# A change to a kernel

A Trainium2 kernel in Tile. Each change is traced through the code before it is run; then its result is given, and at the end why.

## The inputs

From the reference program:

~~~python
D_MODEL = 1024
BATCH = 1
SEQ = 1024
DEPTH = 1
DEC_BATCH = 8
DEC_SEQ = 1
PAST_LEN = 8192
PAGE_SIZE = 128
GROUP_W = D_MODEL // 4
N_PROJ = 9 * GROUP_W
CONV_A_WIDTH = 31
HEAD_DIM = 64
N_HEADS_B = GROUP_W // HEAD_DIM
DIL_CONFIGS = ((128, 1), (512, 4), (2048, 16))
MAX_WINDOW = max(w for w, _ in DIL_CONFIGS)
Q_BLOCK = 128
ATTN_SCALE = 1.0 / math.sqrt(HEAD_DIM)
CONV_C_WIDTH = 3
POOL_WINDOWS = (2, 4, 8, 16)
POOL_GROUP = GROUP_W // len(POOL_WINDOWS)
POOL_STATE = max(POOL_WINDOWS) - 1
FF_DIM = -(-8 * D_MODEL // (3 * 256)) * 256
EPS = 1e-6
NEG = -1e30
kernel_name = "hybrid_conformer_dilattn_shortconv_pool_step"
_first_inputs = setup_inputs
_narrow_inputs = setup_inputs
~~~

The reference program's inputs, by name, type and shape:

~~~text
x_prompt: float32 [1, 1024, 1024]
x_sample: float32 [8, 1, 1024]
cache_win_k: float32 [1, 8, 2048, 4, 64]
cache_win_v: float32 [1, 8, 2048, 4, 64]
state_conv_a: float32 [1, 8, 30, 256]
state_conv_c: float32 [1, 8, 2, 256]
state_pool: float32 [1, 8, 15, 256]
w_in: float32 [1, 1024, 2304]
conv_a_w: float32 [1, 31, 256]
conv_a_b: float32 [1, 256]
ln_a_g: float32 [1, 256]
ln_a_b: float32 [1, 256]
conv_c_w: float32 [1, 3, 256]
pool_w: float32 [1, 4, 64, 64]
pool_scale: float32 [1, 256]
w_out: float32 [1, 1024, 1024]
norm1_g: float32 [1, 1024]
norm2_g: float32 [1, 1024]
w_gu: float32 [1, 1024, 5632]
w_down: float32 [1, 2816, 1024]
final_g: float32 [1024]
~~~

## The kernel

This version passes the check below. Parts that the changes do not touch are left out, as marked.

~~~python
import numpy as np
import concourse.bass as bass
import concourse.tile as tile
import concourse.bacc as _bacc
import concourse.bass_utils as _bu
from concourse import mybir
F32 = mybir.dt.float32
F32R = mybir.dt.float32r
I32 = mybir.dt.int32
AF = mybir.ActivationFunctionType
ALU = mybir.AluOpType
AX = mybir.AxisListType
PSUM = bass.MemoryType.PSUM
DRAM = bass.MemoryType.DRAM
MUL, ADD, SUB, MAX = ALU.mult, ALU.add, ALU.subtract, ALU.max
D = 1024
NS = 8
T = D + NS
# ... lines 19 to 22 left out
MO = (0, 256, 512, 772)
# ... lines 24 to 31 left out
NG, GW, NT, NA, NW, NR = 17, 1064, 8, 7, 10, 2
# ... lines 33 to 75 left out
    def add(self, prio, name, it):
        self.streams.append([prio, name, it, None])
# ... lines 78 to 161 left out
class Slots:
    clock = 0
    def __init__(self, pool, tag, n, shape):
        self.pool, self.tag, self.shape = pool, tag, shape
# ... lines 166 to 169 left out
    def alloc(self, dt=F32, shape=None):
        i = self.free.pop(0)
        self.cnt += 1
        t = self.pool.tile(list(shape or self.shape), dt, tag=f"{self.tag}{i}", name=f"{self.tag}{i}_{self.cnt}")
# ... lines 174 to 176 left out
    def rel(self, *ts):
        for t in ts:
            i, _ = self.own.pop(id(t))
            self.free.append(i)
            Slots.clock += 1
            self.when[i] = Slots.clock
# ... lines 183 to 188 left out
    def add(self, aps):
        self.all += aps
        self.n += len(aps)
# ... lines 192 to 195 left out
    def rel(self, *ts):
        for t in ts:
            self.all.append(self.own.pop(id(t)))
class Multi:
    def __init__(self, *kinds):
        self.kinds, self.tag, self.of = kinds, kinds[0][0].tag, {}
# ... lines 202 to 211 left out
        self.of[id(t)] = k, t
        return t
    def rel(self, *ts):
        for t in ts:
            k, _ = self.of.pop(id(t))
            k.rel(t)
# ... lines 218 to 226 left out
    def rel(self, *ts):
        for t in ts:
            (self.a if id(t) in self.a.own else self.b).rel(t)
def get(slots, **kw):
    if not slots.free:
        def cond():
            return bool(slots.free)
        cond.why = slots.tag
        while not slots.free:
            yield cond
    return slots.alloc(**kw)
def wait(cond):
    if not cond():
        yield cond
# ... lines 241 to 245 left out
def cols(c, pre=0):
    return slice(pre + CO[c], pre + CO[c] + CN[c])
def emit(nc, I, O, pools):
    PLACE.clear()
    S = Sched()
    cp, sb, ps, dr = pools
    G = Slots(sb, "g", NG, [128, GW])
# ... lines 253 to 262 left out
    flags = set()
    def has(*f):
        return lambda: all(x in flags for x in f)
    class Gate:
        tag = "g"
        alloc, rel = G.alloc, G.rel
        @property
        def free(self):
            return G.free if "ea" in flags else []
# ... lines 272 to 286 left out
    def act(out, in_, func, **kw):
        c = (0.0525 if psum(in_) else 0.0945) + nfree(out) / 1200 + 0.093 * len(aps(kw.get("accum_out"), kw.get("bias"), kw.get("scale")))
        return Op("act", c, aps(in_, kw.get("bias"), kw.get("scale")), aps(out, kw.get("accum_out")),
                  lambda: AE.activation(out, in_, func, **kw))
# ... lines 291 to 295 left out
    def tt(out, a, b, op):
        return dve(lambda: V.tensor_tensor(out, a, b, op), out, (a, b))
# ... lines 298 to 307 left out
    def fill(a, v):
        return pool(lambda: GP.memset(a, v), a, ())
# ... lines 310 to 334 left out
    def split(hi, lo, src):
        yield act(hi, src, AF.Copy)
        yield tt(lo, src, hi.bitcast(F32), SUB)
    def R32(a):
        return a.bitcast(F32R)
    def split_in(e, n, *fl):
        hi, lo = e[:, 0, 0:n], e[:, 1, 0:n]
        yield act(R32(hi), lo, AF.Copy)
        yield tt(R32(lo), lo, hi, SUB)
# ... lines 344 to 351 left out
    ones = cp.tile([128, 128], F32, name="ones")
# ... lines 353 to 366 left out
    ccT = dr.tile([D, T], F32, name="ccT")
# ... lines 368 to 371 left out
    def rstd(ss, nt, scale, tag):
        s = cp.tile([128, 4, nt], F32, name=f"rs_{tag}")
        v, r, a, b = (s[:, j, :] for j in range(4))
        yield ts(v, ss, scale, EPS, MUL, ADD)
# ... lines 376 to 382 left out
    def bcast(N, r):
# ... lines 384 to 390 left out
        yield mms(pr[:, 0:N], [(pr[:, o:o + w[t]], ones, dg[:, o:o + w[t]], True, True) for t, o in enumerate(to)])
# ... lines 392 to 397 left out
    def x_tiles(c):
# ... lines 399 to 401 left out
        for k in range(0, 8, per):
            nk = min(per, 8 - k)
            x = yield from get(G, shape=[128, nk, n])
# ... lines 405 to 407 left out
    def raw_split(c, h):
        n = CN[c]
        yield from wait(has(*RAWGATE))
        for j in range(-(-8 // (GW // n))):
            yield from wait(has(("x", c, j)))
            x, k0, nk = xs[c][j]
            for k in range(nk):
                g = n1g[:, k0 + k:k0 + k + 1]
                hi, lo = h[:, 0, k0 + k, 0:n], h[:, 1, k0 + k, 0:n]
                yield act(hi, x[:, k, :], AF.Copy, scale=g)
                yield stt(lo, x[:, k, :], g, hi.bitcast(F32), MUL, SUB)
                flags.add(("h1", c, k0 + k))
    def gain(xg):
        yield from wait(has("prm"))
        for j in range(-(-8 // (GW // CN[0]))):
            yield from wait(has(("x", 0, j)))
            x, k0, nk = xs[0][j]
            for k in range(nk):
                yield act(xg[:, k0 + k, 0:CN[0]], x[:, k, :], AF.Copy, scale=n1g[:, k0 + k:k0 + k + 1])
# ... lines 427 to 448 left out
    def sums2():
# ... lines 450 to 460 left out
        yield act(row[0:1, 0:n], p[0:1, 0:n], AF.Copy)
# ... lines 462 to 464 left out
    def sum_row(p, sq, k, n):
        yield from wait(lambda: k == 0 or ("row", k - 1) in flags)
        yield mm(p[0:1, 0:n], ones[:, 0:1], sq[:, 0:n], k == 0, k == 7)
        TT.rel(sq)
        flags.add(("row", k))
    def factors(*cs):
# ... lines 471 to 475 left out
        yield mms(p[:, 0:e], [(p[:, t + sum(nt[:j]):t + sum(nt[:j]) + 1], SS[c][0:K, o:o + 128], ones[0:K, 0:1], t + j == 0, True)
# ... lines 477 to 479 left out
        r = yield from rstd(p[:, 0:e], e, 1.0 / D, f"n1_{cs[0]}")
# ... lines 481 to 483 left out
    def scaled(c, r):
        n = CN[c]
        pr = yield from bcast(n, r)
        if c == 0:
            rt = yield from get(TT)
            yield act(rt[:, 0:n], pr[:, 0:n], AF.Copy)
# ... lines 490 to 496 left out
        for x, k0, nk in xs[c]:
# ... lines 498 to 501 left out
            G.rel(x)
# ... lines 503 to 519 left out
    def wload():
        for j, (key, src) in enumerate(units):
            if key == ("gu", 0):
                yield from wait(has("mlp"))
            if key[0] == "gu":
                wraw[key] = []
                for x in range(2):
                    r = yield from get(G if key[1] == 0 else RG, shape=[128, 1024])
                    wraw[key].append(r)
                    yield dma(r, src[x])
            elif key[0] == "d":
                r = yield from get(RW)
                wraw[key] = r
                yield dma(r[:, 0:src.shape[1]], src)
            elif j < 4:
                r = yield from get(G, shape=src.shape)
# ... lines 536 to 544 left out
    def wconv():
        yield from wait(has(*WGATE))
        for j, (key, src) in enumerate(units):
# ... lines 548 to 559 left out
            elif key[0] == "d":
                yield from conv_d(key, src.shape[1] // 4, wraw.pop(key))
            else:
# ... lines 563 to 568 left out
                if j < 4:
                    S.add(0.5, "one", wdone(key))
# ... lines 571 to 581 left out
    def conv_gu(key, a1, a2):
# ... lines 583 to 587 left out
        def one(x, src):
# ... lines 589 to 592 left out
        yield from one(1, a11)
# ... lines 594 to 596 left out
        yield from one(5, sm)
        yield tt(a21, a11, a21, SUB)
        yield tt(sm, sm, a11, SUB)
        yield from one(6, sm)
        yield from one(7, a21)
        yield from one(2, a12)
        yield tt(sm, a12, sm, SUB)
        RG.rel(a1)
        yield from one(3, sm)
        TT.rel(tm)
        yield from one(4, a22)
        RG.rel(a2)
    def conv_d(key, h, a1):
# ... lines 610 to 613 left out
        def one(src, *xs):
# ... lines 615 to 622 left out
        yield tt(s2, s1, a11, SUB)
        yield from one(a1[:, 0:2 * h], 1, 2)
        yield from one(tm[:, 0:2 * h], 5, 6)
        yield tt(a21, a11, a21, SUB)
        yield tt(s1, a12, s2, SUB)
        yield from one(a1[:, 2 * h:4 * h], 7, 4)
        RW.rel(a1)
        yield from one(s1, 3)
        TT.rel(tm)
    def wdone(key):
        yield from wait(has(("plain", key[1])))
        G.rel(wraw.pop(key))
# ... lines 635 to 667 left out
    def history(name, i, c, pre, t):
        PREV[name, i, c] = t
        if c == 0:
            yield fill(t[:, 0:pre], 0.0)
        else:
            yield from wait(lambda: (name, i, c - 1) in PREV and ("cur", name, i, c - 1) in flags)
            b = PREV[name, i, c - 1]
            yield act(t[:, 0:pre], b[:, CN[c - 1]:CN[c - 1] + pre], AF.Copy)
# ... lines 676 to 680 left out
    def evac_in(m, c, p):
# ... lines 682 to 688 left out
        if k in (1, 2, 3, 4, 5, 6):
            t = yield from get(TT)
            if raw:
                yield tt(t[:, 0:n], pc, rt, MUL)
                if k == 1:
                    yield act(t[:, 0:n], t[:, 0:n], AF.Tanh, scale=0.5)
            elif k == 1:
                yield act(t[:, 0:n], pc, AF.Tanh, scale=0.5)
            else:
                yield act(t[:, 0:n], pc, AF.Copy)
# ... lines 699 to 706 left out
        elif k == 0:
            if c == 0:
                GA[i] = yield from get(G)
                yield fill(GA[i][:, 0:30], 0.0)
# ... lines 711 to 721 left out
        else:
# ... lines 723 to 734 left out
            else:
                if raw:
                    yield tt(o, pc, rt, MUL)
                else:
                    yield act(o, pc, AF.Copy)
# ... lines 740 to 745 left out
    def tail(name, src, i, n, e, scale=1.0):
        o = yield from get(TT)
        yield act(o[:, 0:n + NS], src[:, e - NS - n:e], AF.Copy, scale=scale)
# ... lines 749 to 755 left out
    def conv_a(i, c0, c1):
        lo, hi = CO[c0], CO[c1] + CN[c1]
        w = min(hi, D) - lo
        yield from wait(has(*[("in", i, x) for x in range(c1 + 1)]))
        g = GA[i][:, lo:hi + 30]
        if c0 == 0:
            acc[i] = yield from get(G)
        a = acc[i][:, lo:hi]
        yield act(a[:, 0:w], g[:, 0:w], AF.Identity, scale=parh[:, i, 0:1], bias=par[:, i, 31:32])
        for j in range(1, 31):
            yield stt(a[:, 0:w], g[:, j:j + w], parh[:, i, j:j + 1], a[:, 0:w], MUL, ADD)
        if c1 == 2:
            s = yield from state(i * 240, 240)
            s3 = s[:, 0:240].rearrange("p (n j) -> p n j", n=8)
            yield tt(s3, s3, par[:, i, 0:30].unsqueeze(1).to_broadcast([128, 8, 30]), MUL)
# ... lines 771 to 775 left out
            G.rel(GA.pop(i))
# ... lines 777 to 780 left out
    def ln_a(c):
# ... lines 782 to 787 left out
        yield mm(p[:, 0:n], ones, t[:, 0:n], True, True)
# ... lines 789 to 799 left out
        yield mms(p[:, 0:len(to)], [(p[:, t:t + 1], s[0][:, o:o + 128], ones[:, 0:1], t == 0, True) for t, o in enumerate(to)])
# ... lines 801 to 809 left out
    def ln_z(c, i, t):
        n = CN[c]
        a = t[:, 0:n]
        yield act(a, a, AF.Identity, scale=parh[:, i, 31:32], bias=parh[:, i, 32:33])
# ... lines 814 to 820 left out
        if all(("lnz", i, x) in flags for x in range(3)):
            G.rel(acc.pop(i))
    def pool_d(i, c, u):
# ... lines 824 to 827 left out
        a = yield from get(TA)
        b = yield from get(TA)
        E = 16 + w
        yield tt(a[:, 1:E], u[:, 1:E], u[:, 0:E - 1], ADD)
        if i == 0:
            yield tt(b[64:128, 3:E], a[64:128, 3:E], a[64:128, 1:E - 2], ADD)
        else:
            yield tt(b[:, 3:E], a[:, 3:E], a[:, 1:E - 2], ADD)
            yield tt(a[:, 7:E], b[:, 7:E], b[:, 3:E - 4], ADD)
            yield tt(b[64:128, 15:E], a[64:128, 15:E], a[64:128, 7:E - 8], ADD)
        if c == 2:
            s = yield from state(480 + i * 120, 120)
            s3 = s[:, 0:120].rearrange("p (n j) -> p n j", n=8)
        if c == 0:
            sm = yield from get(TT)
        for hh in range(2):
            win = (2, 4, 8, 16)[2 * i + hh]
            P = slice(64 * hh, 64 * hh + 64)
            f = (a, b)[hh]
            o = 16
            if c == 2:
                yield red(s[P, 120:128], s3[P, :, 15 - (win - 1):15], ADD)
                yield tt(f[P, E:16 + n], s[P, 120:128], u[P, E:16 + n], ADD)
            if c == 0:
                yield tt(sm[P, 0:16], f[P, 16:32], invc[P, i, :], MUL)
                yield tt(sm[P, 0:16], sm[P, 0:16], u[P, 16:32], SUB)
                o = 32
            yield stt(a[P, o:16 + n], f[P, o:16 + n], invw[P, i:i + 1], u[P, o:16 + n], MUL, SUB)
        if c == 0:
            yield dve(lambda: V.tensor_copy(a[:, 16:32], sm[:, 0:16]), a[:, 16:32], (sm[:, 0:16],))
            TT.rel(sm)
        if c == 2:
            TT.rel(s)
            yield from tail("p_tail", u, i, 15, 16 + CN[c])
        TA.rel(b)
        S.add(3.8, "u", done_with("u", i, c))
        p = yield from get(ST)
        yield mm(p[:, 0:n], pw[:, i, :], a[:, 16:16 + n], True, True)
        TA.rel(a)
        o = yield from get(TT)
        yield act(o[:, 0:n], p[:, 0:n], AF.Identity, scale=par[:, i, 37:38])
        ST.rel(p)
        yield dma(ccT[768 + i * 128:896 + i * 128, cols(c)], o[:, 0:n])
        TT.rel(o)
        flags.add(("yd", i, c))
    def conv_c(i, c, g):
        m = CN[c]
        n = m if c < 2 else m - NS
        if c:
            yield from wait(has(("hist", "cp", i, c - 1)))
        y = yield from get(TT)
        yield act(y[:, 0:m], g[:, 2:2 + m], AF.Copy, scale=par[:, i, 36:37])
        yield stt(y[:, 0:n], g[:, 1:1 + n], par[:, i, 35:36], y[:, 0:n], MUL, ADD)
        yield stt(y[:, 0:n], g[:, 0:n], par[:, i, 34:35], y[:, 0:n], MUL, ADD)
        if c == 2:
            s = yield from state(720 + i * 16, 16)
            s3 = s[:, 0:16].rearrange("p (n j) -> p n j", n=8)
            for j in range(2):
                yield stt(y[:, n:m], s3[:, :, j], par[:, i, 34 + j:35 + j], y[:, n:m], MUL, ADD)
            TT.rel(s)
            yield from tail("c_tail", g, i, 2, 2 + CN[c])
        S.add(2, "cp", done_with("cp", i, c))
        yield from wait(lambda: ("b", i, c) in cbt)
        b = cbt.pop(("b", i, c))
        yield tt(y[:, 0:m], y[:, 0:m], b[:, 0:m], MUL)
        TT.rel(b)
        yield dma(ccT[512 + i * 128:640 + i * 128, cols(c)], y[:, 0:m])
        TT.rel(y)
        flags.add(("yc", i, c))
    QK = {}
    KL = {}
    VT = {}
    BF = {}
    LM = {}
    def in3(m):
        return [("in", m, c) for c in range(3)]
    def width(c):
        return CN[c] if c < 2 else CN[c] - NS
    def alloc_pair(i):
        for h in (2 * i, 2 * i + 1):
# ... lines 908 to 917 stand in the diff
        yield dma(O["vT"][i * 128:(i + 1) * 128, cols(c)], t[:, 0:n])
        nb = n // 128
        b0 = CO[c] // 128
        p = yield from get(ST)
        yield trs(p, [(p[:, b * 128:(b + 1) * 128], t[:, b * 128:(b + 1) * 128], idn) for b in range(nb)])
        yield act(vt[:, b0:b0 + nb, :, 0:64], p[:, 0:nb * 128].rearrange("p (b h d) -> p b h d", b=nb, h=2), AF.Copy)
        ST.rel(p)
        if c == 2:
            yield dve(lambda: V.tensor_copy(smp[:, 1, i, :], t[:, n - NS:n]), smp[:, 1, i, :], (t[:, n - NS:n],))
        TT.rel(t)
        flags.add(("v", i, c))
    def q_split(i, c, t):
        w = width(c)
        q = slice(CO[c], CO[c] + w)
        for hh in range(2):
            P, L = slice(64 * hh, 64 * hh + 64), slice(64 - 64 * hh, 128 - 64 * hh)
            qa = QK[2 * i + hh][1]
            yield act(qa[P, q], t[P, 0:w], AF.Copy)
            yield tt(qa[L, q], t[P, 0:w], qa[P, q].bitcast(F32), SUB)
            flags.add(("q", 2 * i + hh, c))
        if c == 2:
            p = yield from get(MI)
            yield trs(p[0:8, 0:128], [(p[0:8, 0:128], t[:, w:w + NS], idn)])
            yield act(tok[:, i * 128:(i + 1) * 128], p[0:8, 0:128], AF.Copy)
            MI.rel(p)
            yield dve(lambda: V.tensor_copy(smp[:, 0, i, :], t[:, w:w + NS]), smp[:, 0, i, :], (t[:, w:w + NS],))
            flags.add(("qs", i))
        TT.rel(t)
    def k_split(i, c, t):
        w = width(c)
        q = slice(CO[c], CO[c] + w)
        yield dma(O["kT"][i * 128:(i + 1) * 128, cols(c)], t[:, 0:CN[c]])
        for hh in range(2):
            P, L = slice(64 * hh, 64 * hh + 64), slice(64 - 64 * hh, 128 - 64 * hh)
# ... lines 952 to 958 stand in the diff
            flags.add(("ks", i))
        TT.rel(t)
    def pieces(n):
        out = []
        o = 0
        while n - o > 0:
            r = n - o
            w = r if r <= 512 else (512 if r - 512 >= 256 or r == 1024 else 384)
            out.append((o, w))
            o += w
        return out
    BT = {}
    begun = []
    fly = [0]
    def attn():
        yield from wait(has(("in", 6, 0)))
        lm = yield from get(G, shape=[128, D])
        LM["x"] = lm
        yield dma(lm, I["lm"])
        for i in range(2):
# ... lines 979 to 993 stand in the diff
        left = [nb]
        for b in range(b0, b0 + nb):
            es = []
            q = slice(b * 128, (b + 1) * 128)
            todo = pieces(128 * (b + 1))
            need = [len(todo)]
            for j, (o, w) in enumerate(todo):
                yield from wait(lambda: fly[0] < FLY)
# ... lines 1002 to 1015 stand in the diff
        ST.rel(p)
        need[0] -= 1
    def soft(i, hh, c, b, es, m, need, ac, left):
        yield from wait(lambda: need[0] == 0)
        if len(es) > 1:
            yield ts(m[:, 2:3], m[:, 0:1], m[:, 1:2], -0.125, MAX, MUL)
        else:
            yield ts(m[:, 2:3], m[:, 0:1], -0.125, None, MUL)
        yield from wait(has(*[("v", i, x) for x in range(c + 1)]))
        vt = VT[i]
        qi = b - CO[c] // 128
        for e, o, w in es:
            yield act(e[:, 0:w], e[:, 0:w], AF.Exp, scale=0.125, bias=m[:, 2:3])
        for e, o, w in es:
            p = yield from get(ST)
            n = w // 128
            yield trs(p[:, 0:w], [(p[:, j * 128:(j + 1) * 128], e[:, j * 128:(j + 1) * 128], idn) for j in range(n)])
            yield act(e[:, 0:w], p[:, 0:w], AF.Copy)
            ST.rel(p)
            out = ac[:, qi * 65:qi * 65 + 65]
            for j in range(n):
                kb = o // 128 + j
                l, r = e[:, j * 128:(j + 1) * 128], vt[:, kb, hh, :]
                first = ac not in begun
                begun.append(ac)
                yield mms(out, [(out, l, r, first, kb == b)])
            TT.rel(e)
            fly[0] -= 1
        left[0] -= 1
    def attn_out(i, hh, c, ac, left):
        yield from wait(lambda: left[0] == 0)
        nb = width(c) // 128
        h = 2 * i + hh
        if hh == 0:
            BT[i, c] = yield from get(TT)
        yield from wait(lambda: (i, c) in BT)
        bt = BT[i, c][:, 0:nb * 128].rearrange("p (b e) -> p b e", b=nb)
        a3 = ac[:, 0:nb * 65].rearrange("p (b e) -> p b e", b=nb)
        rc = cp.tile([128, nb, 1], F32, name=f"rc{h}_{c}")
        yield dve(lambda: V.reciprocal(rc, a3[:, :, 64:65]), rc, (a3[:, :, 64:65],), n=nb)
        yield tt(bt[:, :, hh * 64:hh * 64 + 64], a3[:, :, 0:64], rc.to_broadcast([128, nb, 64]), MUL)
        AC.rel(ac)
        flags.add(("bt", h, c))
        if hh == 1:
            yield from wait(has(("bt", h - 1, c)))
            if c == 0:
                BF[i] = yield from get(G, shape=[128, T])
            p = yield from get(ST)
            yield trs(p[:, 0:nb * 128], [(p[:, b * 128:(b + 1) * 128], bt[:, b, :], idn) for b in range(nb)])
            yield from wait(lambda: i in BF)
            q = slice(CO[c], CO[c] + nb * 128)
            yield act(BF[i][:, q], p[:, 0:nb * 128], AF.Copy)
            ST.rel(p)
            TT.rel(BT.pop((i, c)))
            flags.add(("B", i, c))
            if c == 2:
                G.rel(VT.pop(i))
    def sample():
        yield from wait(has(("qs", 0), ("qs", 1), ("ks", 0), ("ks", 1)))
        yield dma(qsd[:, :], tok)
        sc = cp.tile([128, 3, 8, 4], F32, name="sc")
        left = [12]
        def one(a, c, qb):
            kt = yield from get(TT)
            yield dma(kt, I["kg"][a, c])
            yield tt(kt, kt, qb, MUL)
            yield red(sc[:, c, 2 * a:2 * a + 2, :].rearrange("p n h -> p (n h)"), kt.rearrange("p (g d) -> p g d", d=64), ADD)
            TT.rel(kt)
            left[0] -= 1
        for a in range(4):
            qb = yield from get(TT)
            yield dma(qb, qsd[2 * a:2 * a + 2, :].rearrange("n c -> (n c)").partition_broadcast(128))
            for c in range(3):
                S.add(20, "sk", one(a, c, qb))
                yield from wait(lambda: left[0] <= 11 - 3 * a - c + (1 if c < 2 else 0))
            TT.rel(qb)
        pm = cp.tile([128, 2, 8, 4], F32, name="pm")
        yield tt(smp[:, 0], smp[:, 0], smp[:, 2], MUL)
        for i in range(2):
            yield tt(pm[:, i], smp[:, 0, i, :].unsqueeze(2).to_broadcast([128, 8, 4]),
                     hm[:, i, :].unsqueeze(1).to_broadcast([128, 8, 4]), MUL)
# ... lines 1097 to 1099 left out
        yield act(s32[0:32, 0:384], p[0:32, 0:384], AF.Copy)
        MI.rel(p)
        p = yield from get(MI)
        yield mms(p[0:32, 0:1], [(p[0:32, 0:1], pm[:, i].rearrange("p n h -> p (n h)"), ones[:, 0:1], i == 0, i == 1) for i in range(2)])
# ... lines 1104 to 1108 left out
        yield act(s32[0:32, 0:385], s32[0:32, 0:385], AF.Exp, scale=0.125, bias=sm[:, 1:2], accum_out=sm[:, 2:3])
# ... lines 1110 to 1116 left out
        yield act(pself, p[:, 0:16].rearrange("p (i n) -> p i n", i=2), AF.Copy)
# ... lines 1118 to 1121 left out
        def weigh(n, i):
            v = yield from get(TA, shape=[128, 384])
            yield dma(v, I["vg"][n, i])
            b = yield from get(TA, shape=[128, 384])
            for hh in range(2):
                yield dma(b[64 * hh:64 * hh + 64, :], psd[4 * n + 2 * i + hh, :].partition_broadcast(64))
# ... lines 1128 to 1137 left out
        for i in range(2):
            yield tt(pself[:, i], smp[:, 1, i, :], pself[:, i], MUL)
            yield tt(BF[i][:, D:T], pself[:, i], o8[:, i], ADD)
# ... lines 1141 to 1153 left out
    def cc_one(c, k, h):
# ... lines 1155 to 1166 left out
        if k in (2, 3) and all(("cc", x, KO.index(k)) in flags for x in range(3)):
            G.rel(BF.pop(k - 2))
# ... lines 1169 to 1181 left out
    def stat2(n, key):
# ... lines 1183 to 1185 left out
        for j, x in enumerate(s):
            yield mms(p[:, 0:len(to)], [(p[:, t:t + 1], x[:, o:o + 128], ones[:, 0:1], t + j == 0, j == len(s) - 1) for t, o in enumerate(to)])
            TM.rel(x) if id(x) in TM.of else TT.rel(x)
        r = yield from rstd(p[:, 0:len(to)], len(to), 1.0 / D, "".join(map(str, key)))
# ... lines 1190 to 1192 left out
    def norm2(c):
# ... lines 1194 to 1196 left out
        if not R2:
            R2.append((yield from get(G, shape=[128, T])))
        yield act(R2[0][:, q], pr[:, 0:n], AF.Copy)
# ... lines 1200 to 1203 left out
    def grab_h(c):
        t = yield from get(H[c], shape=[128, (12, 8, 12)[c], 2, EW])
        EA.add([t[:, j] for j in range(t.shape[1])])
    def grab_small():
        yield from wait(has("mlp", "BS"))
        for _ in range(NA):
            t = yield from get(TA, shape=[128, 2, EW])
            EA.add([t[:, :, :]])
    def grab_raw():
        yield from wait(has("mlp"))
        for _ in range(4):
            t = yield from get(G, shape=[128, 4, EW])
            rbg.append(t)
            RB.add([t[:, x, :] for x in range(4)])
    def halves(kind, count, keep):
        for _ in range(count):
            t = yield from get(G, shape=[128, 2, 2, EW])
# ... lines 1221 to 1229 left out
    def combos(e, b12, n, done, prio):
        lo = {x: e[x][:, 1, 0:n] for x in e}
        yield tt(lo[5], b12[:, 0:n], lo[1], SUB)
        S.add(prio, "hs", done(1))
        yield tt(lo[6], lo[3], lo[5], SUB)
        S.add(prio, "hs", done(5))
        yield tt(lo[7], lo[3], b12[:, 0:n], SUB)
        S.add(prio, "hs", done(3))
        S.add(prio, "hs", done(7))
        yield tt(lo[4], lo[2], lo[6], SUB)
# ... lines 1240 to 1243 left out
    def build(p):
        n = MN[2 * p]
        qa, qb = (slice(MO[2 * p + x], MO[2 * p + x] + n) for x in range(2))
# ... lines 1247 to 1250 left out
        for k in range(4):
            raw = []
            for x, kk, q in ((0, k, qa), (0, k + 4, qa), (1, k, qb), (1, k + 4, qb)):
# ... lines 1254 to 1261 left out
        if p == 1:
            G.rel(R2.pop())
    def sums(p, k, raw, n):
# ... lines 1265 to 1284 left out
        yield tt(d[5], b12, b11, SUB)
        S.add(prio, "rb", drop(raw[0], 0, f(1)))
        S.add(prio, "hs", done(2, b21))
        yield tt(d[6], b22, d[5], SUB)
        S.add(prio, "hs", done(5, d[5]))
        yield tt(d[7], b22, b12, SUB)
# ... lines 1291 to 1294 left out
        yield tt(d[4], b21, d[6], SUB)
# ... lines 1296 to 1299 left out
    def x2_out(m, part):
        q = slice(0, CO[2]) if part == 0 else slice(CO[2], T)
# ... lines 1302 to 1304 left out
    def x2_free(k):
        for m in (k, k + 4):
            yield from wait(has(("x2d", m, 0), ("x2d", m, 1)))
            G.rel(x2[m])
            x2[m] = None
        flags.add(("x2free", k))
    def x2_back():
        for m in range(8):
            t = yield from get(G, shape=[128, T])
# ... lines 1314 to 1334 left out
    def sum_copy(key, p, bk, nm):
# ... lines 1336 to 1338 left out
        yield act(t[:, 0:n], BANK[key, p, bk][:, 0:n], AF.Copy)
# ... lines 1340 to 1454 left out
    def hidden(j, p):
# ... lines 1456 to 1464 left out
        if j == NJ - 1:
            e[5] = yield from get(SE)
            yield act(R32(e[5][:, 0, 0:n]), b12[:, 0:n], AF.Copy)
            yield tt(R32(e[5][:, 1, 0:n]), b12[:, 0:n], e[5][:, 0, 0:n], SUB)
# ... lines 1469 to 1505 left out
    def down_post(b, mp, p):
        key, n = ("d", b, mp), MN[2 * p]
        m1, m2 = 2 * mp, 2 * mp + 1
        qa, qb = (slice(MO[2 * p + x], MO[2 * p + x] + n) for x in range(2))
# ... lines 1510 to 1513 left out
        def c11():
            yield from wait(ready(m1))
            k = BANK.pop((key, p, "X"))
            yield tt(x2[m1][:, qa], k[:, 0:n], x2[m1][:, qa], ADD)
            MB.rel(k)
            done(m1, 0)
        def add(m, q, bk, x):
            yield from wait(ready(m))
            k = BANK.pop((key, p, bk))
            yield tt(x2[m][:, q], k[:, 0:n], x2[m][:, q], ADD)
            MB.rel(k)
            yield from wait(has((key, p, "u2")))
            yield tt(x2[m][:, q], TV[key, p, "u2"][0][:, 0:n], x2[m][:, q], ADD)
            u2_done(key, p)
            done(m, x)
# ... lines 1529 to 1535 left out
        def post(x):
            it = {1: lambda: sum_copy(key, p, "X", "p1"), 5: lambda: sum_copy(key, p, "Y", "p5"), 6: lambda: sum_u2(key, p),
                  7: c22, 2: c11, 3: lambda: add(m1, qb, "Y", 1), 4: lambda: add(m2, qa, "Z", 0)}[x]()
            S.add(-1, "down", it)
        return post
    def last_post(m, x, b):
        n, q = MN[x], slice(MO[x], MO[x] + MN[x])
# ... lines 1543 to 1565 left out
    def square(m, x):
        n, q = MN[x], slice(MO[x], MO[x] + MN[x])
# ... lines 1568 to 1578 left out
    def final(x):
        n, q = MN[x], slice(MO[x], MO[x] + MN[x])
# ... lines 1581 to 1583 left out
        if last:
            rt = yield from get(TT)
            yield act(rt[:, 0:n], pr[:, 0:n], AF.Copy)
        for m0 in (0, 2, 4, 6):
            y = yield from get(WO, shape=[128, 2, n])
            for k in range(2):
                m = m0 + k
                if last and m in POOLM:
                    yield act(y[:, k, :], x2[m][:, q], AF.Copy, scale=fng[:, m:m + 1])
# ... lines 1593 to 1600 left out
    def copies():
        t = 60.0
        for a in range(2):
            src, dst = ((I["cache_k"], O["k_old"]), (I["cache_v"], O["v_old"]))[a]
            for n in range(8):
                L = 2047 * 256
                for o in (0, L // 2):
# ... lines 1608 to 1610 left out
                    yield dma(dst[n, o:o + L // 2].rearrange("(p e) -> p e", p=16),
                              src[n, 256 + o:256 + o + L // 2].rearrange("(p e) -> p e", p=16))
    def retire(kind, tiles_):
        yield from wait(lambda: "gu" in flags and len(kind.all) == kind.n)
        kind.all, kind.n = [], 0
        G.rel(*tiles_)
    mtg = []
    def drop_raw():
        yield from wait(lambda: ("rawdone", 1, 1) in flags and len(RB.all) == RB.n)
        RB.all, RB.n = [], 0
        G.rel(*rbg)
    def main():
# ... lines 1623 to 1642 left out
        for s, cs, key in ((0, (0, 1), "out"), (1, (0, 1, 2), "out"), (0, (2,), "out2")):
            if key == "out":
                for m in range(4 * s, 4 * s + 4):
                    t = yield from get(G, shape=[128, T])
                    S.add(2, "x2", iter([dma(t, I["xR"][m * 128:(m + 1) * 128, :])]))
# ... lines 1648 to 1679 left out
        for i, p in order:
# ... lines 1681 to 1683 left out
            if i == 0:
                def freed(p=p):
                    if p:
                        G.rel(*wraw.pop(("gu", 0)))
# ... lines 1688 to 1718 left out
    def start():
        yield fill(ones, 1.0)
        yield fill(ln3, LN3X8)
# ... lines 1722 to 1743 left out
    def warm():
        p = yield from get(MM)
        while ("xg", 0) not in flags:
            yield mms(p[:, 0:64], [(p[:, 0:64], ones, ones[:, 0:64], True, True)])
# ... lines 1748 to 1762 left out
def _consts():
# ... lines 1764 to 1779 left out
    t = lm(p[:, None] + 896 - np.arange(D)[None])
# ... lines 1781 to 1816 left out
def kernel(**inputs):
    arrays = _pack({k: np.asarray(v) for k, v in inputs.items()})
    nc = _bacc.Bacc("TRN2", target_bir_lowering=False, num_devices=1, dynamic_dma_scratch_size=1024)
    I = {n: nc.dram_tensor(n, a.shape, F32, kind="ExternalInput").ap() for n, a in arrays.items()}
    O = {n: nc.dram_tensor(f"out_{n}", s, F32, kind="ExternalOutput").ap() for n, s in _OUT.items()}
    with tile.TileContext(nc) as tc, tc.manual_schedule(), tc.tile_pool(name="cp", bufs=1) as cp, \
            tc.tile_pool(name="sb", bufs=1) as sb, tc.tile_pool(name="ps", bufs=1, space=PSUM) as ps, \
# ... lines 1824 to 1828 left out
    y = y.transpose(2, 1, 0).reshape(T, D)
    def kv(n):
        t = o[f"{n}T"].T.reshape(T, 4, 64)
        old = o[f"{n}_old"].reshape(1, 8, 2047, 4, 64)
        return t[None, None, :D], np.concatenate([old, t[None, D:, None]], axis=2)
# ... lines 1834 to 1838 left out
    return tuple(np.ascontiguousarray(v) for v in (y[None, :D], y[D:, None], kp, vp, ap, c_p, pp, ks, vs, as_, cs, p_s))
~~~

## The check

Each version is built for the chip and then run in the instruction-level simulator with its race detector on. The run must end, and the outputs must be finite and agree with the reference within bounds. A version can fail by a data race, a semaphore race, a deadlock, NaN or inf, wrong values, a read of memory that it has not written, or a refusal by the build. The simulator fills memory that was never written with NaN and refuses most reads of bytes that still belong to an earlier tile. Tile gives a tile its slot at its first write; tiles of one tag take their slots in the order in which the code first writes them, while other ready work may be reordered; a deadlock over slots is found when the kernel is built. The race detector takes semaphore waits and drains, with what follows from them, as order. Queue order serves between TensorE's matmuls and transposes, except in the row-tile case below; on another engine it does not order a compute instruction's write after an earlier compute instruction's read, whatever the distance. It also counts as data races, when nothing orders them, two engines on one PSUM bank and 32-partition quadrant, reads included; two matmuls from different row tiles of one tiling mode into one bank and quadrant; and two Pool instructions in which different Q7 cores both read or both write the same 16 partitions, the cores being counted from each operand's start partition. A wait on an engine's compute instruction covers its earlier compute instructions. Most reads of SBUF or PSUM bytes last written under another tensor's name are refused, padding included.

## Change 1, to the kernel above

~~~diff
--- before.py
+++ after.py
@@ -908,10 +908,15 @@
             a = yield from get(G, dt=F32R, shape=[128, D])
             b = yield from get(G, dt=F32R, shape=[128, D])
             QK[h] = (a, b)
-        KL[i] = yield from get(G, dt=F32R, shape=[128, D])
+            KL[h] = yield from get(G, dt=F32R, shape=[128, D])
+            L = 64 - 64 * (h % 2)
+            S.add(2, "one", zero(h, KL[h][L:L + 64, :]))
         vt = yield from get(G, shape=[128, 8, 2, 65])
         VT[i] = vt
         S.add(0, "one", iter([fill(vt[:, :, :, 64:65], 1.0)]))
+    def zero(h, a):
+        yield act(a, ones[0:64, 0:1].to_broadcast([64, D]), AF.Copy, scale=0.0)
+        flags.add(("kz", h))
     def v_tok(i, c, t):
         n = CN[c]
         vt = VT[i]
@@ -952,7 +957,7 @@
             ka = QK[2 * i + hh][0]
             yield act(ka[P, q], t[P, 0:w], AF.Copy)
             yield act(ka[L, q], t[P, 0:w], AF.Copy)
-            yield tt(KL[i][P, q], t[P, 0:w], ka[P, q].bitcast(F32), SUB)
+            yield tt(KL[2 * i + hh][P, q], t[P, 0:w], ka[P, q].bitcast(F32), SUB)
             flags.add(("k", 2 * i + hh, c))
         if c == 2:
             yield dve(lambda: V.tensor_copy(smp[:, 2, i, :], t[:, w:w + NS]), smp[:, 2, i, :], (t[:, w:w + NS],))
@@ -979,15 +984,13 @@
             for c in range(3):
                 for hh in range(2):
                     yield from attn_head(i, hh, c)
-            G.rel(KL.pop(i))
         G.rel(LM.pop("x"))
     def attn_head(i, hh, c):
         h = 2 * i + hh
-        yield from wait(has(*[(x, h, y) for x in "kq" for y in range(c + 1)]))
+        yield from wait(has(("kz", h), *[(x, h, y) for x in "kq" for y in range(c + 1)]))
         ka, qa = QK[h]
-        kl = KL[i]
+        kl = KL[h]
         lm = LM["x"]
-        P = slice(64 * hh, 64 * hh + 64)
         b0, nb = CO[c] // 128, width(c) // 128
         M = cp.tile([128, 3, nb], F32, name=f"M{h}_{c}")
         ac = yield from get(AC)
@@ -1002,14 +1005,14 @@
                 fly[0] += 1
                 p = yield from get(ST)
                 yield mms(p[:, 0:w], [(p[:, 0:w], qa[:, q], ka[:, o:o + w], True, False),
-                                      (p[:, 0:w], qa[P, q], kl[P, o:o + w], False, True)])
+                                      (p[:, 0:w], qa[:, q], kl[:, o:o + w], False, True)])
                 e = yield from get(TT)
                 es.append((e, o, w))
                 S.add(3.3, "max", amax(p, e, w, lm[:, 896 - 128 * b + o:896 - 128 * b + o + w], M[:, j, b - b0:b - b0 + 1], need))
             S.add(3.2, "soft", soft(i, hh, c, b, es, M[:, :, b - b0], need, ac, left))
         S.add(3.1, "head", attn_out(i, hh, c, ac, left))
         if c == 2:
-            G.rel(*QK.pop(h))
+            G.rel(*QK.pop(h), KL.pop(h))
     def amax(p, e, w, tab, m, need):
         yield dve(lambda: V.tensor_tensor_reduce(e[:, 0:w], p[:, 0:w], tab, 1.0, -3e38, ADD, MAX, m), e[:, 0:w],
                   (p[:, 0:w], tab), extra=(m,))
~~~

### Trace

1. Hunks in diff order.
 - `alloc_pair`: `KL` is keyed by head. There are two F32R tiles `[128, D]` per pair instead of one, from `G` (tags `g0` to `g16`). Each gets a stream `zero(h, KL[h][L:L+64, :])`.
 - New `zero`: a ScalarE Copy of a broadcast `ones` column with scale 0.0, then flag `("kz", h)`.
 - `k_split`: the low part of k goes to `KL[2 * i + hh][P, q]`.
 - `attn`: `G.rel(KL.pop(i))` is removed.
 - `attn_head`: the wait gains `("kz", h)`, `kl = KL[h]`, and `P` is removed.
 - Second score matmul: operands go from 64 to 128 partitions. Output is still `p[:, 0:w]`, one ST bank.
 - End of chunk 2: `KL.pop(h)` is released with the two QK tiles.

2. Which halves does each head use? For h=0, hh=0: L = 64, P = 0:64, and `k_split` has L = slice(64, 128). For h=1: L = 0, P = 64:128, with L = slice(0, 64). For h=3: `h % 2` is 1, giving L = 0 and P = 64:128. The zeroed half and the written half are disjoint and together cover 128 partitions in every head.

3. Is the sum still the same? `q_split` writes the high part to `qa[P]` and `t - hi` to `qa[L]`. `ka` holds k high in both halves, so matmul one gives (qhi + qlo)·khi. Matmul two now gives qhi·klo + qlo·0. Earlier it gave qhi·klo only. `qa[L]` is finite data, so the added term is exactly zero.

4. Is `kl[:, o:o + w]` written in full before it is read? For c=0, b=0, `pieces(128)` gives (0, 128). For the last block, b=7, `pieces(1024)` gives (0, 512) and (512, 512). Columns 0:1024 on the zero half come from `zero`, whose output has D = 1024 columns. On half P, chunk c writes `CO[c]` to `CO[c] + width(c)`, and `width(2)` drops the 8 sample columns, which ends at D. Block b of chunk c reads only up to 128(b+1), inside chunks 0..c, and the wait names k for every y up to c. The zero half is closed by `has(("kz", h), ...)`: the flag is set only after the yielded activation, so the matmul is traced after it and Tile records the read-after-write.

5. Is the new activation legal? Input `ones[0:64, 0:1].to_broadcast([64, D])` is fp32 SBUF with a zero step in the free dimension; partitions come from dim 0. Output is 64 partitions starting at 0 or 64, dtype F32R. Input and output starts differ for even heads, as they do in the existing `act(ka[L, q], t[P, 0:w], AF.Copy)`. `scale=0.0` is an immediate, and 0.0 × 1.0 is finite zero. The F32R producer rounds on output, and zero is representable.

6. Is `ones` written by then? `start` begins with `yield fill(ones, 1.0)`, and `warm` and `bcast` already feed it to TensorE. Projections must exist before attention, so a trace ahead of that fill would be surprising. The caller of `alloc_pair` is left out.

7. Python binding: `zero` is defined after `alloc_pair` but in the same `emit`, and it is looked up when called. `h` and the slice are passed as arguments, so the loop does not rebind them. `S.add(prio, name, it)` receives a generator. `alloc_pair` assigns `KL[h]` before `VT[i]`. The gate used by the caller of `k_split` is left out.

8. Matmul pair: the first has start True, stop False; the second False, True, with the same output `p[:, 0:w]`. Earlier the second sat on a 64-row tile. Now both use all 128 rows, so there is no mixing of row tiles in one bank. By the Trainium skill's PSUM page, a matmul without `first_mm` adds where the bit is set, and the first set it on all w columns. w ≤ 512 fits one bank. F32R operands are on both sides.

9. Does the release come too early? `G.rel(*QK.pop(h), KL.pop(h))` runs after all score matmuls of head h, chunk 2, are yielded. Those are the only readers of `kl`, since `soft` reads `e` and `vt`. `k_split` for chunk 2 of that head is finished, because its k flag was awaited. The removed release after the i loop took no wait with it. A later tenant of the slot gets its order from Tile's release on all accessors. A later `zero` on a popped tile is impossible, as kz was awaited.

10. Write against write in one tile: `zero` (ScalarE) and `tt` (the vector subtract) touch disjoint halves. Even if tracking is coarse, either order is harmless. The first write fixes the slot, and each tag `g{i}` has one live tile by `Slots` bookkeeping.

11. Slots: NG = 17. One pair takes 2·2 + 2 + 1 = 7, formerly 6; both pairs take 14, formerly 12. With `lm` that is 15, and with both `GA` tiles 17. The two `acc` tiles would make 19, where the old total was 17. Can that lock? `acc` is asked for in `conv_a`, a consumer that holds no PSUM at that line. `BF[i]` is asked for in `attn_out` after `AC.rel`. Head 0 needs neither to reach its chunk 2 release, which now frees three slots at once. The danger is `acc` being taken first and pair 1's allocation then holding up the chunk 2 projections that head 0 needs. That depends on the projection order and on where `alloc_pair` is called, both left out. If chunks of one projection run together, `conv_a` finishes and gives back `GA`, and `ln_z` later gives back `acc`. If the order is chunk-major, 14 + 4 + 1 exceeds 17 and a cycle is possible.

12. SBUF size: the tags and their count are unchanged, and a `[128, 1024]` tile is 4096 bytes inside 4256. There is no growth.

13. Weighing: data flow, coverage, legality and PSUM flags all close. The riskiest new read is the zero half of `kl`, closed by `has(("kz", h), ...)`. The remaining risk is two more live `G` slots against 17. The printed lines make a cycle possible but do not force it. The forecast is a pass, with deadlock as the clear second.

Verdict before the run: it passes the check (chance of passing: 62 in 100).

### Result

The version passed the check. It also gave the right result on a Trainium2 chip.

## Why change 1 passed

A near version was refused by the build:

~~~text
AssertionError: memset: ap has dtype dt.float32r, which MEMSET cannot write (the compiler back end fails NEFF generation with NCC_IXCG864, an ISA check); memset a float32 bitcast of the access pattern instead, ap.bitcast(dt.float32), which fills it with the constant's float32 bits (a float32r matmul truncates the low 12 mantissa bits of whatever the tile holds)
  line 1761, in emit: S.run()
  line 161, in run: self.emit(st, op)
  line 112, in emit: r = op.fn()
  line 309, in <lambda>: return pool(lambda: GP.memset(a, v), a, ())
~~~

From that version to this one:

~~~diff
--- before.py
+++ after.py
@@ -911,8 +911,11 @@
             KL[h] = yield from get(G, dt=F32R, shape=[128, D])
             L = 64 - 64 * (h % 2)
-            S.add(0, "one", iter([fill(KL[h][L:L + 64, :], 0.0)]))
+            S.add(2, "one", zero(h, KL[h][L:L + 64, :]))
         vt = yield from get(G, shape=[128, 8, 2, 65])
         VT[i] = vt
         S.add(0, "one", iter([fill(vt[:, :, :, 64:65], 1.0)]))
+    def zero(h, a):
+        yield act(a, ones[0:64, 0:1].to_broadcast([64, D]), AF.Copy, scale=0.0)
+        flags.add(("kz", h))
     def v_tok(i, c, t):
         n = CN[c]
@@ -985,5 +988,5 @@
     def attn_head(i, hh, c):
         h = 2 * i + hh
-        yield from wait(has(*[(x, h, y) for x in "kq" for y in range(c + 1)]))
+        yield from wait(has(("kz", h), *[(x, h, y) for x in "kq" for y in range(c + 1)]))
         ka, qa = QK[h]
         kl = KL[h]
~~~

The change widens the low-part score matmul to `qa[:, q]` against `kl[:, o:o + w]`, so the 64 rows of `kl` that `k_split` never writes now enter the contraction. They face `qa[L, q]`, which holds the nonzero low part of q, so they must be exactly zero and written before the read.

Two printed lines do this. `zero` writes `[64, D]` with `AF.Copy, scale=0.0`, and `has(("kz", h), ...)` holds `attn_head` until that write has been traced. The other half is `KL[2 * i + hh][P, q]`, and `L = 64 - 64 * (h % 2)` picks the complement of P for every head.

The instruction matters too. The near version filled the same half with `fill(KL[h][L:L + 64, :], 0.0)`, a `GP.memset` on a tile allocated with `dt=F32R`. The build refused it: "ap has dtype dt.float32r, which MEMSET cannot write". That rule comes from the message. The ScalarE copy from the fp32 `ones` into the F32R tile is accepted, as `act(ka[L, q], t[P, 0:w], AF.Copy)` already was.

The near version also lacked the `kz` wait. Its build stopped at the memset, so what a missing wait would do is not run.

The trace in hindsight. The forecast was right. Steps 2 to 5 decided it: complementary halves, a zero added term, the `kz` flag, a legal ScalarE write into F32R.

The counts of step 11 hold: 14 + 1 + 2 + 2 = 19 now, and 12 + 1 + 2 + 2 = 17 before. That 19 exceeds 17 shows only that not all can be live together; it leaves a cycle possible, as the step says, and does not prove one. Step 9 has a slip: the removed `G.rel(KL.pop(i))` stood inside the `i` loop, after its `c` loop, not "after the i loop"; its conclusion does not depend on this.

Steps 6, 7 and 11 leaned on left-out lines: the `fill(ones, 1.0)` order, the `k_split` gate, and where `alloc_pair` is called. The pass settles the `G` slot doubt and the `ones` doubt for this version.

To carry over. When a half-height matmul is widened to all 128 partitions and the added rows are to contribute nothing, check that the added rows of one operand are zeroed before the first read, that the write is traced ahead of that read (here by a flag), and that the zeroing instruction may write the tile's dtype; a memset may not write float32r.
